# A change to a kernel

A Trainium2 kernel in Tile. Each change is traced through the code before it is run; then its result is given, and at the end why.

## The reference

~~~python
import math
import jax, jax.numpy as jnp
from jax import lax
import numpy as np
D_MODEL = 2048
BATCH = 1
SEQ = 256
DEPTH = 2
MIX_WIDTH = D_MODEL
GLA_HEADS = 8
GLA_DV = (MIX_WIDTH // 2) // GLA_HEADS
GLA_DK = GLA_DV // 2
GLA_GATE_RANK = 16
GLA_GATE_TAU = 16.0
GLA_CHUNK = 64
SB_HEADS = 8
SB_DH = (MIX_WIDTH // 2) // SB_HEADS
SB_BLOCK = 128
D_FF = 4 * D_MODEL
EPS = 1e-6
COL_SIZES = (
    GLA_HEADS * GLA_DK,
    GLA_HEADS * GLA_DK,
    GLA_HEADS * GLA_DV,
    GLA_HEADS * GLA_DV,
    GLA_GATE_RANK,
    SB_HEADS * SB_DH,
    SB_HEADS * SB_DH,
    SB_HEADS * SB_DH,
)
D_IN = sum(COL_SIZES)
COL_SPLITS = tuple(int(v) for v in np.cumsum(COL_SIZES)[:-1])
kernel_name = "hybrid_gla_stickbreaking_parallel_heads"
def rms_norm(x, g):
    xf = x.astype(jnp.float32)
    y = xf * lax.rsqrt(jnp.mean(xf * xf, axis=-1, keepdims=True) + EPS)
    return (y * g.astype(jnp.float32)).astype(x.dtype)
def split_heads(t, n_heads):
    b, s, _ = t.shape
    return t.reshape(b, s, n_heads, -1).transpose(0, 2, 1, 3)
def gla_chunked(q, k, v, log_a):
    b_, h_, t_, dk = q.shape
    dv = v.shape[-1]
    n = t_ // GLA_CHUNK
    f32 = jnp.float32
    q = q.astype(f32).reshape(b_, h_, n, GLA_CHUNK, dk) * (dk ** -0.5)
    k = k.astype(f32).reshape(b_, h_, n, GLA_CHUNK, dk)
    v = v.astype(f32).reshape(b_, h_, n, GLA_CHUNK, dv)
    g = log_a.astype(f32).reshape(b_, h_, n, GLA_CHUNK, dk)
    bcum = jnp.cumsum(g, axis=3)
    b_last = bcum[:, :, :, -1:, :]
    q_e = q * jnp.exp(bcum)
    k_e = k * jnp.exp(-bcum)
    causal = jnp.tril(jnp.ones((GLA_CHUNK, GLA_CHUNK), dtype=bool))
    scores = jnp.einsum('bhncd,bhnsd->bhncs', q_e, k_e)
    scores = jnp.where(causal, scores, 0.0)
    o_intra = jnp.einsum('bhncs,bhnse->bhnce', scores, v)
    k_dec = k * jnp.exp(b_last - bcum)
    u = jnp.einsum('bhncd,bhnce->bhnde', k_dec, v)
    decay = jnp.exp(b_last[:, :, :, 0, :])
    def step(state, inp):
        d, uu = inp
        return d[..., None] * state + uu, state
    s0 = jnp.zeros((b_, h_, dk, dv), f32)
    _, s_prev = lax.scan(step, s0, (jnp.moveaxis(decay, 2, 0), jnp.moveaxis(u, 2, 0)))
    s_prev = jnp.moveaxis(s_prev, 0, 2)
    o_inter = jnp.einsum('bhncd,bhnde->bhnce', q_e, s_prev)
    return (o_intra + o_inter).reshape(b_, h_, t_, dv)
def stick_breaking_attention(q, k, v):
    b_, h_, t_, d = q.shape
    n_blocks = t_ // SB_BLOCK
    qf = q.astype(jnp.float32)
    kf = k.astype(jnp.float32)
    vf = v.astype(jnp.float32)
    scale = 1.0 / math.sqrt(d)
    key_pos = jnp.arange(t_)
    def one_block(i):
        start = i * SB_BLOCK
        qb = lax.dynamic_slice_in_dim(qf, start, SB_BLOCK, axis=2)
        z = jnp.einsum('bhqd,bhkd->bhqk', qb, kf) * scale
        q_pos = start + jnp.arange(SB_BLOCK)
        mask = key_pos[None, :] < q_pos[:, None]
        log_beta = jax.nn.log_sigmoid(z)
        log_1m = jnp.where(mask, jax.nn.log_sigmoid(-z), 0.0)
        suffix = lax.cumsum(log_1m, axis=3, reverse=True) - log_1m
        a = jnp.where(mask, jnp.exp(log_beta + suffix), 0.0)
        return jnp.einsum('bhqk,bhkd->bhqd', a, vf)
    out = lax.map(one_block, jnp.arange(n_blocks))
    return jnp.moveaxis(out, 0, 2).reshape(b_, h_, t_, d)
def hybrid_layer(x, attn_norm, w_in, w_gate_up, b_gate, gla_out_norm,
                 sb_q_norm, sb_k_norm, sb_out_norm, w_o, mlp_norm, w_up, w_down):
    b_, s_, _ = x.shape
    h = rms_norm(x, attn_norm)
    proj = jnp.einsum('bsd,de->bse', h, w_in)
    g_q, g_k, g_v, g_gate, g_lr, s_q, s_k, s_v = jnp.split(proj, COL_SPLITS, axis=-1)
    gate_logits = jnp.einsum('bsr,re->bse', g_lr, w_gate_up) + b_gate
    log_a = jax.nn.log_sigmoid(gate_logits.astype(jnp.float32)) / GLA_GATE_TAU
    o_gla = gla_chunked(split_heads(g_q, GLA_HEADS), split_heads(g_k, GLA_HEADS),
                        split_heads(g_v, GLA_HEADS), split_heads(log_a, GLA_HEADS))
    o_gla = rms_norm(o_gla.transpose(0, 2, 1, 3), gla_out_norm).astype(x.dtype)
    o_gla = o_gla * jax.nn.silu(g_gate.reshape(b_, s_, GLA_HEADS, GLA_DV))
    o_gla = o_gla.reshape(b_, s_, GLA_HEADS * GLA_DV)
    sq = rms_norm(split_heads(s_q, SB_HEADS), sb_q_norm)
    sk = rms_norm(split_heads(s_k, SB_HEADS), sb_k_norm)
    o_sb = stick_breaking_attention(sq, sk, split_heads(s_v, SB_HEADS))
    o_sb = rms_norm(o_sb.transpose(0, 2, 1, 3), sb_out_norm).astype(x.dtype)
    o_sb = o_sb.reshape(b_, s_, SB_HEADS * SB_DH)
    mixed = jnp.concatenate([o_gla, o_sb], axis=-1)
    x = x + jnp.einsum('bse,ed->bsd', mixed, w_o)
    hm = rms_norm(x, mlp_norm)
    up = jnp.square(jax.nn.relu(jnp.einsum('bsd,df->bsf', hm, w_up)))
    return x + jnp.einsum('bsf,fd->bsd', up, w_down)
def setup_inputs(seed: int = 0) -> dict:
    key = jax.random.key(seed)
    ks = jax.random.split(key, 16)
    f32 = jnp.float32
    nrm = lambda k, shape, s: jax.random.normal(k, shape, f32) * s
    gain = lambda k, shape: 1.0 + 0.02 * jax.random.normal(k, shape, f32)
    return {
        "x": jax.random.normal(ks[0], (BATCH, SEQ, D_MODEL), f32),
        "attn_norm": gain(ks[1], (DEPTH, D_MODEL)),
        "w_in": nrm(ks[2], (DEPTH, D_MODEL, D_IN), D_MODEL ** -0.5),
        "w_gate_up": nrm(ks[3], (DEPTH, GLA_GATE_RANK, GLA_HEADS * GLA_DK), GLA_GATE_RANK ** -0.5),
        "b_gate": nrm(ks[4], (DEPTH, GLA_HEADS * GLA_DK), 0.1),
        "gla_out_norm": gain(ks[5], (DEPTH, GLA_DV)),
        "sb_q_norm": gain(ks[6], (DEPTH, SB_DH)),
        "sb_k_norm": gain(ks[7], (DEPTH, SB_DH)),
        "sb_out_norm": gain(ks[8], (DEPTH, SB_DH)),
        "w_o": nrm(ks[9], (DEPTH, MIX_WIDTH, D_MODEL), MIX_WIDTH ** -0.5),
        "mlp_norm": gain(ks[10], (DEPTH, D_MODEL)),
        "w_up": nrm(ks[11], (DEPTH, D_MODEL, D_FF), D_MODEL ** -0.5),
        "w_down": nrm(ks[12], (DEPTH, D_FF, D_MODEL), D_FF ** -0.5),
    }
def reference(x, attn_norm, w_in, w_gate_up, b_gate, gla_out_norm, sb_q_norm,
              sb_k_norm, sb_out_norm, w_o, mlp_norm, w_up, w_down):
    for l in range(DEPTH):
        x = hybrid_layer(x, attn_norm[l], w_in[l], w_gate_up[l], b_gate[l], gla_out_norm[l],
                         sb_q_norm[l], sb_k_norm[l], sb_out_norm[l], w_o[l],
                         mlp_norm[l], w_up[l], w_down[l])
    return x
_drawn_inputs = setup_inputs
def setup_inputs(seed=0):
    import zlib
    import numpy as np
    out = dict(_drawn_inputs(seed))
    spreads = {}
    factors = {'b_gate': 2.973,
     'gla_out_norm': 6.064,
     'sb_q_norm': 7.746,
     'sb_k_norm': 8.0,
     'sb_out_norm': 3.82}
    for name, (base, spread) in spreads.items():
        noise = np.random.default_rng([zlib.crc32(name.encode()), seed]).standard_normal(out[name].shape)
        drawn = base * np.exp(spread * noise) if base else spread * noise
        out[name] = __import__('jax').numpy.asarray(drawn.astype(out[name].dtype))
    for name, factor in factors.items():
        out[name] = (out[name] * factor).astype(out[name].dtype)
    return out
~~~

## The kernel

This version passes the check below. Parts that the changes do not touch are left out, as marked.

~~~python
import heapq
import math
from contextlib import ExitStack, nullcontext
import concourse.bass as bass
import concourse.tile as tile
from concourse import mybir
from concourse._compat import with_exitstack
from concourse.masks import make_identity
F32 = mybir.dt.float32
F32R = mybir.dt.float32r
BF16 = mybir.dt.bfloat16
AF = mybir.ActivationFunctionType
ALU = mybir.AluOpType
AX = mybir.AxisListType
P = 128
EPS = 1e-6
WARM0, WARM1 = 8, 13
T2 = 5
# ... lines 19 to 24 stand in the diff
DEPTH = 2
D = 2048
T = 256
NT = T // P
KT = D // P
# ... lines 30 to 40 left out
class Plan:
# ... lines 42 to 44 left out
    class Hold:
        def __init__(self, kind):
            self.kind = kind
            self.m = None
            self.left = 0
# ... lines 50 to 67 left out
    def add(self, engine, length, fn, *deps, lag=0.0):
        self.pieces.append(Plan.Piece(engine, length, fn, Plan.flat(deps), lag))
        return self.pieces[-1]
# ... lines 71 to 74 left out
    def take(self, kind, piece):
        hold = Plan.Hold(kind)
        piece.takes.append(hold)
        return hold
    def release(self, hold, *pieces):
        for p in Plan.flat(pieces):
            p.frees.append(hold)
            hold.left += 1
# ... lines 83 to 109 left out
        at = dict.fromkeys(self.pieces, 0.0)
# ... lines 111 to 201 left out
):
# ... lines 203 to 205 left out
    def nm(s):
        uid[0] += 1
        return f"{s}_{uid[0]}"
# ... lines 209 to 211 left out
    ppool = ctx.enter_context(tc.tile_pool(name="parts", bufs=4))
    wpool = ctx.enter_context(tc.tile_pool(name="weights", bufs=3, side="right"))
    tpool = ctx.enter_context(tc.tile_pool(name="temps", bufs=2, side="right"))
# ... lines 215 to 217 left out
    def open_scope(space, **want):
# ... lines 219 to 221 left out
        for key, bufs in want.items():
            pools[key] = es.enter_context(
                tc.tile_pool(
                    name=nm(key), bufs=bufs, reuse_waits="tile",
# ... lines 226 to 229 left out
    def act_tile(dt, shape=(P, 4, T)):
        return apool.tile(list(shape), dt, tag="act", name=nm("act"))
    def new_bank(m):
        return pools["m"].tile([P, 512], F32, tag=f"m{m}", name=nm(f"m{m}_"))
# ... lines 234 to 237 left out
    ATT = ("wg", "ident16", "mask16", "tri", "nones", "gmask", "reset", "v4", "lr", "lrT", "ha", "hh", "hl", "hA", "on", "dec", "S", "kdz", "kd", "eg")
    MLP = ("whi5", "dlo", "sxh", "sx", "ts", "raw2")
    MANUAL = {mybir.EngineType.PE, mybir.EngineType.DVE, mybir.EngineType.Activation}
    def tmp(tag, shape, dt=F32, bufs=2):
# ... lines 242 to 247 stand in the diff
        return ap.bitcast(F32)
    nc.scalar.preload_act_table_set("natural_log_exp_and_others")
    ident = cpool.tile([P, P], F32, name="ident")
    make_identity(nc, ident)
    kdz = {}
    kc = {}
# ... lines 254 to 260 stand in the diff
        ):
            kc[key] = tmp(key, shape, dt, bufs=1)
        ident16, mask16, tri, nones, gmask, reset = (
            kc[k] for k in ("ident16", "mask16", "tri", "nones", "gmask", "reset")
        )
        nc.vector.tensor_copy(ident16, ident)
        nc.gpsimd.memset(mask16, 0.0)
        nc.gpsimd.affine_select(
# ... lines 269 to 275 stand in the diff
            base=0, pattern=[[-1, P]], channel_multiplier=1,
        )
        nc.vector.tensor_copy(tri, tri_f)
        nc.gpsimd.memset(nones_f, -1.0)
        nc.vector.tensor_copy(nones, nones_f)
        nc.gpsimd.memset(gmask, 1.0)
        for half in range(2):
            nc.gpsimd.affine_select(
                out=gmask[half * CHUNK : (half + 1) * CHUNK, :],
                in_=gmask[half * CHUNK : (half + 1) * CHUNK, :],
                compare_op=ALU.is_ge, fill=0.0,
                base=0, pattern=[[1, CHUNK]], channel_multiplier=-1,
            )
        nc.gpsimd.memset(reset, 1.0)
        nc.gpsimd.memset(
            reset.rearrange("p (n c) -> p n c", c=CHUNK)[:, :, 0:1], 0.0
        )
        new_kdz()
        kc["lrT"] = tmp("lrT", [RANK + 1, T], bufs=1)
        nc.gpsimd.memset(kc["lrT"], 1.0)
    NA = KT * DEPTH
    NB = NA + 4 * DEPTH
# ... lines 298 to 306 stand in the diff
            )
            cols[key] = (b, r, n)
            r += DEPTH * n
    def turn_gains(b):
        n = (NA, NB)[b]
        pg = ps_tile()
        nc.tensor.transpose(pg[:, :n], graw[b], ident[:n, :n])
        return nc.vector.tensor_copy(gcol[b], pg[:, :n]).ins
    def gain(key, l, k=0):
        b, r0, n = cols[key]
        c = r0 + l * n + k
        return gcol[b][:, c : c + 1]
    def load_gate_up(l):
        kc["wg"] = tmp("wg", [RANK + 1, 512], bufs=1)
# ... lines 321 to 331 stand in the diff
        nc.vector.scalar_tensor_tensor(
# ... lines 333 to 345 left out
    newest = {}
# ... lines 347 to 358 left out
    def inv_rms_parts(ss, n, width):
        v, y, t, t2, rr = stat(n), stat(n), stat(n), stat(n), stat(n)
# ... lines 361 to 370 left out
    class Operand:
        def __init__(self, key):
# ... lines 373 to 375 left out
            self.holds = {}
        def pair(self, i):
            self.t[i] = act_tile(F32R, (P, 2, 2, T))
# ... lines 379 to 382 left out
        def both(self, k):
# ... lines 384 to 397 stand in the diff
            nc.vector.tensor_tensor(e[0][:, 0, :], a11, s, ALU.subtract)
            nc.vector.tensor_tensor(e[0][:, 1, :], a12, e[0][:, 0, :], ALU.subtract)
        def high():
            if e:
                if keep:
                    op.x[i] = act_tile(F32R, (P, 4, 2, P))
                else:
                    op.x[i] = tmp(tag, [P, 3, 2, P], F32R, bufs=len(FAST))
                todo.append((op.x[i], e[0]))
            if i not in op.t:
                todo.append((op.pair(i), t))
            for d, src in todo:
                nc.scalar.activation(d[:, :, 0, :], src, AF.Copy)
        def low():
            for d, src in todo:
                nc.vector.tensor_tensor(d[:, :, 1, :], src, f32(d[:, :, 0, :]), ALU.subtract)
        return sums, high, low
    def operand_parts(op, n, h2, key, l, place):
        i = 2 * n + h2
        got = []
# ... lines 418 to 427 left out
        def high():
            d = op.pair(i)
            for j, (src, g) in enumerate(got):
                his.append(
                    nc.scalar.activation(d[:, j, 0, :], src, AF.Copy, scale=g).ins
                )
        def low():
            d = op.t[i]
            for j, (src, g) in enumerate(got):
# ... lines 437 to 444 stand in the diff
        return turn, high, low, scaled
    turned0 = {}
    def norm_operand(op, n, key, l, between=None):
        both = [operand_parts(op, n, h2, key, l, ps_tile) for h2 in range(2)]
        got = None
        if between:
            for part in both:
                part[0]()
            got = between()
        for h2, (turn, high, low, scaled) in enumerate(both):
            i = 2 * n + h2
            if not between:
                turn()
            high()
            low()
            if fast(i):
                k = FAST.index(i)
                if k % 2 == 0:
                    turned0["t"] = act_tile(F32, (P, 2, 2, T))
# ... lines 464 to 472 stand in the diff
    def new_ssq():
        return spool.tile([P, NT, 4], F32, tag="ssq", name=nm("ssq"), bufs=2)
    def wait_on_x(n):
        pw = ps_tile()
        for _ in range(n):
            nc.tensor.transpose(pw[:, :P], ident, ident)
    def weight_parts(w2d, r0, c0, kt, width, fine=False, halves=1, order=lambda k: None):
# ... lines 480 to 485 left out
        for s in range(2):
            hk = kt // 2
            hi = ppool.tile([P, hk, full], F32R, tag="whi", name=nm("whi"), bufs=4)
            lo = ppool.tile([P, hk, full], F32R, tag="wlo", name=nm("wlo"), bufs=4)
            step = 1 if fine else hk
            for q in range(0, hk, step):
                r = raw[:, s * hk + q : s * hk + q + step, :width]
                h = hi[:, q : q + step, :width]
                dep = order(s * hk + q)
                with tc.issue_after(dep) if dep else nullcontext():
                    newest["hi"] = nc.scalar.activation(h, r, AF.Copy).ins
                with tc.issue_after(st["first"]) if fine else nullcontext():
                    newest["lo"] = nc.vector.tensor_tensor(
                        lo[:, q : q + step, :width], r, f32(h), ALU.subtract
                    ).ins
            yield hi, lo
    def first_unit(op, w2d, c0, width, hooks, order):
        acc = [new_bank(m) for m in (5, 7)]
        ahead = None
        for i in range(4):
            def prep(i):
                return list(weight_parts(
# ... lines 508 to 511 left out
            for s, (whi, wlo) in enumerate(parts):
                for j in range(2):
                    k = 4 * i + 2 * s + j
                    xh, xl = op.parts(k)
                    for tt in range(NT):
# ... lines 517 to 522 left out
                        ).ins
# ... lines 524 to 529 left out
    st = {}
    his = []
    hT = Operand("hT")
    ssq_first = new_ssq()
    load_x(0, parts=2)
    load_gains(0, (("attn", attn_norm, KT),))
    wait_on_x(WARM0)
    st["first"] = norm_operand(hT, 0, "attn", 0, lambda: turn_gains(0))
    wait_on_x(WARM1)
    hooks = {}
    def next_x(n):
        load_x(n)
        with tc.issue_after(st["mm"]):
            norm_operand(hT, n, "attn", 0)
    for n, when in ((1, (0, 0)), (2, (0, 1)), (3, (1, 1))):
        hooks[when] = lambda n=n: next_x(n)
    for n in range(4):
        after((3, 5, 6, 7)[n], lambda n=n: norm_squares(n, ssq_first))
# ... lines 548 to 554 left out
    MM, TR, V2, V1, A2, A1 = 0.227, 0.108, 1.15, 0.61, 1.0, 0.55
# ... lines 556 to 558 left out
    plan = Plan()
    add, aside, take, release = plan.add, plan.aside, plan.take, plan.release
    free = {m: [] for m in range(1, 9)}
    banks = {}
    done, x_done, natural, last = {}, {}, {}, {}
# ... lines 564 to 570 left out
        got = slots[kind]
        before = got[-DEEP[kind]] if len(got) >= DEEP[kind] else []
        got.append([])
        return before, got[-1]
    def lazy(make):
        box = []
        def get():
            if not box:
                box.append(make())
            return box[0]
        return get
    def full_tile():
        return lazy(lambda: act_tile(F32, (P, NT, 512)))
    def combine(dst, a, b, op=ALU.add):
        nc.vector.tensor_tensor(dst, a, b, op)
# ... lines 586 to 592 stand in the diff
            tot = stat(NT)
            box["rr"], box["parts"] = inv_rms_parts(tot, NT, D)
            nc.vector.tensor_reduce(tot, ss(), AX.X, ALU.add)
            box["parts"][0]()
        a = add("DVE", 0.3, total, *deps)
        b = add("ACT", 0.6, lambda: box["parts"][1](), a)
        box["done"] = add("DVE", 0.4, lambda: box["parts"][2](), b)
        return box
    class Unit:
        def __init__(self, l, kind, q=0, n2=0):
            self.l, self.kind, self.q, self.n2 = l, kind, q, n2
        def at(self, *key):
# ... lines 605 to 615 stand in the diff
        if added(u, j) and not by_columns(u, j):
            return ((2, 4, 3, 8),) * 2
        return ((2, 3), (5, 7), (1, 6), (4,)) if is_fast else ((2, 4), (3, 8))
    def weights(u, i):
        if u.kind == "o":
            src = w_o[u.l][2 * i * P : (2 * i + 2) * P, u.n2 * 1024 : (u.n2 + 1) * 1024]
        elif u.kind == "up":
            c0 = u.q * 2048 + u.n2 * 1024
            src = w_up[u.l][2 * i * P : (2 * i + 2) * P, c0 : c0 + 1024]
        elif u.kind in ROWS:
# ... lines 626 to 636 left out
        box = []
        kind = "r" if count["load"] % RAWS >= 3 else "w"
# ... lines 639 to 650 left out
        before, readers = slot(kind)
        piece = add("SP", 2.9, fn, opened["mlp"] if kind == "r" else [], lag=LAND)
        piece.after = before
        return (lambda: box[0]), piece, readers
    def parts(src, readers, deps, n=2, by_dma=False, view=None, cols=None):
        box = {}
        kind = "p"
# ... lines 658 to 665 left out
        before, users = slot(kind)
# ... lines 667 to 697 left out
    def steps(u, op, j, is_fast, r, ld, readers):
# ... lines 699 to 724 left out
        def first():
            box["13"] = tmp("ts", [P, 2, 512], bufs=1)
            ends = r().rearrange("p k (c n) -> p (k c) n", c=2)[:, ::3, :]
            combine(box["13"], ends, w(0, 1)().unsqueeze(1).to_broadcast([P, 2, 512]))
        box = {}
        t13 = add("DVE", V2, first, ld, sums13[-1] if sums13 else [], opened["mlp"])
        t2 = vector(w(0, 1), lambda: box["13"][:, 0, :], w(1, 1), t13)
        sums13.append([])
        low = parts(lambda: row(1), readers, ld)
# ... lines 734 to 745 left out
    def product(m, blocks, box, begin, end):
        if begin:
            banks[m] = new_bank(m)
        for i, (a, c) in enumerate(blocks):
# ... lines 750 to 753 left out
            nc.tensor.matmul(o, ah, lo, start=False, stop=False)
# ... lines 755 to 766 stand in the diff
            "ACT", A1 * (2 if is_fast else 1), lambda: part(1), e,
            opened["mlp"] if is_fast and tag else [],
        )
        if is_fast and tag is None:
# ... lines 771 to 786 stand in the diff
        free[m] = [b, c]
        return c
    def down_tail(u):
        end = u.kind == "down" and u.q == 3 and u.l + 1 == DEPTH
        n2 = u.n2
        x11, x21, x12, x22 = (
            (lambda ap=xb[2 * n2 + c][:, tt, :]: ap) for c in range(2) for tt in range(2)
        )
        box = {}
# ... lines 796 to 805 stand in the diff
            ]
            w = vector(dw, bk(6), dw, c, p[6], op=ALU.subtract)
            a = vector(x12, dw, x12, w, s[0])
# ... lines 809 to 814 stand in the diff
            if end:
                n = 2 * n2 + c
# ... lines 817 to 827 left out
    def up_tail(u):
        box = {}
        into = u.kind not in ROWS
        norm = R[u.l]["up"] if into else R[u.l + 1]["in"]
        holds = {}
        def y(h, tt):
            return lambda: box[h][:, tt, :]
        def copy():
# ... lines 836 to 850 stand in the diff
            box["r", h] = []
# ... lines 852 to 864 left out
        def turn(h):
            op = up.setdefault((u.l, u.q), Operand("up"))
            for i, m in enumerate(((5, 7), (1, 6))[h]):
                def turn_one(i=i, m=m):
                    pt = box["p", h, i] = new_bank(m)
                    for j in range(2):
                        for tt in range(NT):
                            c = (2 * i + j) * P
                            nc.tensor.transpose(
                                pt[:, j * T + tt * P : j * T + (tt + 1) * P],
# ... lines 875 to 881 stand in the diff
                    )
# ... lines 883 to 893 stand in the diff
        order, quick = unit_order(u)
        op = {"o": mixed, "up": hm, "down": up.get((u.l, u.q)), **dict.fromkeys(ROWS, hN)}[u.kind]
        final = u.kind in ("down", "o") and u.n2 == 1 or u.at("up", 3, 1)
        of_pair, uses = {j: 0 for j in order}, []
        for j in order:
            uses.append(step_banks(u, j, j in quick)[of_pair[j]])
# ... lines 900 to 988 left out
    def core(engine, length, fn, *deps, lag=0.0):
        p = add(engine, length, fn, *deps, opened["att"], lag=lag)
        using["att"].append(p)
        return p
# ... lines 993 to 996 left out
    def into_bank(length, fn, *deps):
        box = {}
        def run():
            box["ps"] = new_bank(box["hold"].m)
            fn(box["ps"])
# ... lines 1002 to 1004 left out
    def into(m):
        def place(length, fn, *deps):
            box = {}
            def run():
                box["ps"] = new_bank(m)
                fn(box["ps"])
            return aside(length, run, *deps, free[m]), (lambda: box["ps"]), m
        return place
# ... lines 1013 to 1018 left out
        box = {}
# ... lines 1020 to 1032 left out
    def heads_norm(rows, w, *deps):
        nh = w // P
# ... lines 1035 to 1041 stand in the diff
                nc.vector.tensor_reduce(
                    ss()[:, i * nh : (i + 1) * nh],
# ... lines 1044 to 1050 stand in the diff
                "DVE", 0.15 + w * 1.06e-3,
                lambda i=i, row=row: mul_heads(row(), row(), rr()[:, i * nh : (i + 1) * nh], nh),
                ready,
            )
            for i, (row, _) in enumerate(rows)
# ... lines 1056 to 1064 left out
        a, pt, hold = into_bank(4 * TR, turn, *deps)
# ... lines 1066 to 1074 left out
    def scores(qT, kT, h, *deps):
# ... lines 1076 to 1096 left out
        first = between(1.5, begin, *deps)
# ... lines 1098 to 1142 left out
        was_used.update(ha=[c], hh=[d])
        for hold in z["holds"]:
# ... lines 1145 to 1164 left out
        a, po, hold = into_bank(1.4, outs, *deps)
# ... lines 1166 to 1171 left out
    def to_operand(op, i, o, gcol, turn_in, *deps, sums=False):
# ... lines 1173 to 1177 left out
        box = {}
        a, pt, hold = turn_in(4 * TR, turn, *deps)
# ... lines 1180 to 1186 stand in the diff
        def low():
            d = op.t[i]
            nc.vector.scalar_tensor_tensor(
                d[:, :, 1, :], s(), gcol(), f32(d[:, :, 0, :]), ALU.mult, ALU.subtract
# ... lines 1191 to 1198 stand in the diff
        c = done["o", 0, i] = add("DVE", 0.75, low, b)
        done_with(hold, b, c)
        using["att"].extend((b, c))
        return a
    def attend(l):
# ... lines 1204 to 1212 left out
        def begin():
# ... lines 1214 to 1225 stand in the diff
            add("NONE", 0.0, None, free[m]).gives = [hold]
        got = {}
        nat = {k: full_tile() for k in ("a", "q")}
        holds = {}
        v = {}
        if l == 0:
# ... lines 1232 to 1237 stand in the diff
                nc.vector.scalar_tensor_tensor(
# ... lines 1239 to 1241 left out
            small = R["small"] = core("DVE", 0.6, gains, a)
            release(hold, small)
        def scaled(dst, m, c, w, tt):
            nc.scalar.activation(
                dst()[:, tt, c[0] : c[0] + w], banks[m][:, c[1] : c[1] + w], AF.Copy,
                scale=rst(tt),
            )
# ... lines 1249 to 1282 left out
        def head_group(g):
            first = {}
# ... lines 1285 to 1309 left out
                "DVE", 0.42, lambda: nc.vector.tensor_copy(kc["lrT"][:RANK, :], plr()[:RANK, :T]),
# ... lines 1311 to 1316 left out
        def gates(b, *deps):
            def logits(pl):
                for e in range(2):
                    ee = 2 * b + e
                    nc.tensor.matmul(
                        pl[:, e * T : (e + 1) * T], kc["wg"][:, ee * P : (ee + 1) * P], kc["lrT"],
# ... lines 1323 to 1326 left out
            def logs():
# ... lines 1328 to 1334 stand in the diff
            def least():
                nc.vector.scalar_tensor_tensor(
# ... lines 1337 to 1343 stand in the diff
                        box["c"][:, es], kc["reset"], box["a"][:, es], 0.0, ALU.mult, ALU.add
                    )
            def decays():
                eb, enb, _ = got["e"]
                nc.scalar.activation(fl(eb, b), box["c"], AF.Exp, scale=1.0 / GATE_TAU)
                nc.scalar.activation(fl(enb, b), box["c"], AF.Exp, scale=-1.0 / GATE_TAU)
            def rest():
# ... lines 1351 to 1355 left out
            def decay_rest():
                nc.scalar.activation(fl(got["e"][2], b), box["a"], AF.Exp, scale=1.0 / GATE_TAU)
            def chunk_decay():
                nc.gpsimd.tensor_copy(
                    got["dec"][:, 2 * b : 2 * b + 2, :],
                    got["e"][0][:, 2 * b : 2 * b + 2, :].rearrange(
                        "p e (n c) -> p e n c", c=CHUNK
# ... lines 1363 to 1375 stand in the diff
                for j in range(2):
                    for tt in range(NT):
                        c = (2 * b + j) * P
                        nc.tensor.transpose(
                            pt[:, j * T + tt * P : j * T + (tt + 1) * P],
# ... lines 1381 to 1412 left out
                c = core("DVE", 0.69, lambda bs=bs, pt=pt: nc.vector.tensor_tensor(
                    got["ke"]()[:, bs, :], pt(), got["e"][1][:, bs, :], ALU.mult
                ), a, prev)
# ... lines 1416 to 1418 left out
                d = core("DVE", 0.69, lambda bs=bs, pt=pt: nc.vector.tensor_tensor(
                    got["kd"]()[:, bs, :], pt(), got["e"][2][:, bs, :], ALU.mult
                ), a)
# ... lines 1422 to 1438 left out
        def gla_pair(e, v, vc, *deps):
# ... lines 1440 to 1463 left out
            def carry():
                S = box["S"] = tmp("S", [P, 3, P], bufs=2)
                nc.vector.tensor_copy(S[:, 0, :], pu()[:, :P])
                for n in (1, 2):
                    nc.vector.scalar_tensor_tensor(
                        S[:, n, :], S[:, n - 1, :], got["dec"][:, e, n : n + 1],
# ... lines 1470 to 1476 stand in the diff
                    nc.gpsimd.memset(sc[ps, :, off], 0.0)
            def masked():
                for half in range(2):
                    ps = slice(half * CHUNK, (half + 1) * CHUNK)
                    nc.vector.tensor_tensor(
                        box["sc"][ps, :, ps],
                        psc()[ps, : 4 * CHUNK].rearrange("p (b c) -> p b c", c=CHUNK),
                        kc["gmask"][ps, :].unsqueeze(1).to_broadcast([CHUNK, 4, CHUNK]), ALU.mult,
                    )
# ... lines 1486 to 1491 stand in the diff
                def out(j, tt):
                    return po[:, (2 * j + tt) * P : (2 * j + tt + 1) * P]
                sc, S, z = box["sc"], box["S"], got["z", e // 2]
                for j in range(2):
                    for tt in range(NT):
                        nc.tensor.matmul(
                            out(j, tt), sc[:, 2 * tt + j, :],
# ... lines 1499 to 1501 left out
                for j, n in ((0, 3), (0, 2), (1, 3), (1, 2), (0, 1), (1, 1)):
# ... lines 1503 to 1506 left out
                        start=False, stop=True, skip_group_check=True,
# ... lines 1508 to 1513 stand in the diff
                ons["t", e // 2] = lazy(lambda: act_tile(F32, (P, 2, 512)))
            t = ons["t", e // 2]
            o = lambda: t()[:, e % 2, :]
            b, muls = normed(po, hold, o, a, ons.get(("copy", e - 1)) if e % 2 else [])
            if e % 2 == 0:
                ons["hold", e // 2] = take("act", b)
# ... lines 1520 to 1522 left out
        def gate(g, y, done_of, hold):
            ends = []
# ... lines 1525 to 1532 stand in the diff
                def least(gx=gx, box=box):
                    nc.vector.scalar_tensor_tensor(
# ... lines 1535 to 1540 stand in the diff
                )
# ... lines 1542 to 1547 stand in the diff
                def gated(o=o, hp=hp):
                    o4 = o().rearrange("p (h t d) -> p h t d", h=2, t=NT)
                    for tt in range(NT):
                        c = hp * 2 * P
# ... lines 1552 to 1555 left out
                        )
# ... lines 1557 to 1563 stand in the diff
            if kind == "ua":
                def low_rank(tt, m):
                    if tt == 0:
                        got["lr"] = tmp("lr", [P, NT, RANK], bufs=1)
# ... lines 1568 to 1629 left out
    mixed = hm = None
    up = {}
    before = [add("PE", 12 * MM, None) for _ in range(5)]
# ... lines 1633 to 1650 left out
    def run_units(units, was):
        after_tail = None
        for u in units:
# ... lines 1654 to 1658 left out
            if u.at("o", 0, 1):
                ss = lazy(new_ssq)
                R[u.l]["up"] = norm_end(ss, [squares(n, ss) for n in range(4)])
            if u.at("down", 3, 1) and u.l + 1 < DEPTH:
                ss = lazy(new_ssq)
                R[u.l + 1]["in"] = norm_end(ss, [squares(n, ss) for n in range(4)])
    run_units([Unit(-1, k) for k in ROWS], None)
    for l in range(DEPTH):
        mixed, hm = Operand("mixed"), Operand("hm")
# ... lines 1668 to 1671 left out
        units = [Unit(l, "o", 0, n2) for n2 in range(2)]
        units += [Unit(l, k, q, n2) for q in range(4) for k in ("up", "down") for n2 in range(2)]
        if l + 1 < DEPTH:
            hN = Operand("hT")
# ... lines 1676 to 1682 stand in the diff
]
_OUTS = [((1, 256, 2048), "float32")]
def build(shapes):
# ... lines 1686 to 1690 left out
    for name in _INS:
        shape, dtype = shapes[name]
        args.append(
            nc.dram_tensor(
# ... lines 1695 to 1697 left out
    for i, (shape, dtype) in enumerate(_OUTS):
        dt = _mybir.dt.from_np(_np.dtype(dtype))
        args.append(nc.dram_tensor(f"out_{i}_dram", shape, dt, kind="ExternalOutput").ap())
# ... lines 1701 to 1710 left out
~~~

## The check

Each version is built for the chip and then run in the instruction-level simulator with its race detector on. The run must end, and the outputs must be finite and agree with the reference within bounds. A version can fail by a data race, a semaphore race, a deadlock, NaN or inf, wrong values, a read of memory that it has not written, or a refusal by the build. The simulator fills memory that was never written with NaN and refuses most reads of bytes that still belong to an earlier tile. Tile gives a tile its slot at its first write; tiles of one tag take their slots in the order in which the code first writes them, while other ready work may be reordered; a deadlock over slots is found when the kernel is built. The race detector takes semaphore waits and drains, with what follows from them, as order. Queue order serves between TensorE's matmuls and transposes, except in the row-tile case below; on another engine it does not order a compute instruction's write after an earlier compute instruction's read, whatever the distance. It also counts as data races, when nothing orders them, two engines on one PSUM bank and 32-partition quadrant, reads included; two matmuls from different row tiles of one tiling mode into one bank and quadrant; and two Pool instructions in which different Q7 cores both read or both write the same 16 partitions, the cores being counted from each operand's start partition. A wait on an engine's compute instruction covers its earlier compute instructions. Most reads of SBUF or PSUM bytes last written under another tensor's name are refused, padding included.

## Change 1, to the kernel above

~~~diff
--- before.py
+++ after.py
@@ -19,6 +19,11 @@
 STEPS = [0, 0, 1, 1, 1, 2, 3, 1, 3, 2, 3, 3, 4, 4, 5, 5, 6, 5, 5, 6, 6, 6, 7, 7]
 FAST = (1, 3, 5, 6)
 ADDED = (2, 7)
+STEPSO = [4, 5, 0, 5, 4, 6, 6, 0, 0, 1, 0, 1, 1, 7, 2, 1, 7, 3, 2, 3]
+STEPSP = [4, 4, 0, 0, 0, 5, 0, 1, 1, 5, 1, 1, 6, 2, 6, 2, 3, 2, 3, 3, 3, 2, 7, 7]
+FASTO = (0, 1, 2, 3)
+FASTO0 = (0, 1)
+ADDEDO = (5, 7)
 ROWS = ("iv", "ik", "qk")
 BIG = ("up", "down") + ROWS
 ACTS = 17
@@ -242,6 +247,13 @@
         pool = pools["att"] if tag in ATT else pools["mlp"] if tag in MLP else tpool
         return pool.tile(list(shape), dt, tag=tag, name=nm(tag), bufs=bufs)
     open_scope("psum", m=1)
+    turn_of = [0]
+    def t2_tile(hold=None, shape=(P, 512)):
+        if hold is None:
+            m = turn_of[0] = (turn_of[0] + 1) % T2
+        else:
+            m = hold.m
+        return tpool.tile(list(shape), F32, tag=f"t2_{m}", name=nm("t"), bufs=1)
     def stat(n):
         return spool.tile([P, n], F32, tag=f"st{n}", name=nm("st"))
     def f32(ap):
@@ -254,7 +266,7 @@
     def new_kdz():
         kdz["t"] = tmp("kdz", [P, 3, 512], bufs=1)
         nc.gpsimd.memset(kdz["t"], 0.0)
-    def build_constants():
+    def build_constants(holds):
         for key, shape, dt in (
             ("ident16", (P, P), BF16), ("mask16", (P, P), BF16), ("tri", (P, P), F32R),
             ("nones", (P, P), F32R), ("gmask", (P, CHUNK), F32), ("reset", (P, T), F32),
@@ -269,7 +281,7 @@
             out=mask16, in_=mask16, compare_op=ALU.is_gt, fill=NEG,
             base=0, pattern=[[1, P]], channel_multiplier=-1,
         )
-        tri_f, nones_f = (tmp("t2", [P, 512], bufs=T2)[:, :P] for _ in range(2))
+        tri_f, nones_f = (t2_tile(hold)[:, :P] for hold in holds)
         nc.gpsimd.memset(tri_f, -1.0)
         nc.gpsimd.affine_select(
             out=tri_f, in_=tri_f, compare_op=ALU.is_ge, fill=0.0,
@@ -298,9 +310,9 @@
     graw = {}
     gcol = [cpool.tile([P, NA], F32, name="gcol_a"), cpool.tile([P, NB], F32, name="gcol_b")]
     cols = {}
-    def load_gains(b, srcs):
+    def load_gains(b, srcs, hold=None):
         r = 0
-        graw[b] = tmp("t2", [P, 512], bufs=T2)[: (NA, NB)[b], :P]
+        graw[b] = t2_tile(hold)[: (NA, NB)[b], :P]
         for key, src, n in srcs:
             nc.sync.dma_start(
                 graw[b][r : r + DEPTH * n, :], src.rearrange("l (k p) -> (l k) p", p=P)
@@ -321,11 +333,11 @@
         nc.sync.dma_start(kc["wg"][0:RANK], w_gate_up[l])
         nc.sync.dma_start(kc["wg"][RANK : RANK + 1], b_gate[l : l + 1, :])
     gqk = cpool.tile([P, DEPTH], F32, name="gqk")
-    def load_small():
+    def load_small(hold):
         load_gains(1, (
             ("sq", sb_q_norm, 1), ("sk", sb_k_norm, 1), ("mlp", mlp_norm, KT),
             ("gla", gla_out_norm, 1), ("so", sb_out_norm, 1),
-        ))
+        ), hold)
     def finish_small():
         turn_gains(1)
         rq, rk = cols["sq"][1], cols["sk"][1]
@@ -384,14 +396,14 @@
             return self.t[k // 2][:, k % 2].rearrange("p a t -> p (a t)")
     def fast(i):
         return i in FAST
-    def forms(op, i, t, tag):
+    def forms(op, i, t, tag, hold):
         keep = tag is None
         e = []
         todo = []
         def sums():
             a11, a21, a12, a22 = (t[:, k, r * P : (r + 1) * P] for k in range(2) for r in range(2))
             n = 4 if keep else 3
-            e.append(tmp("t2", [P, 512], bufs=T2)[:, : n * P].rearrange("p (k c) -> p k c", c=P))
+            e.append(t2_tile(hold)[:, : n * P].rearrange("p (k c) -> p k c", c=P))
             s = e[0][:, 3, :] if keep else a21
             nc.vector.tensor_tensor(e[0][:, 2, :], a21, a11, ALU.subtract)
             nc.vector.tensor_tensor(s, a21, a22, ALU.subtract)
@@ -437,8 +449,8 @@
                 nc.vector.scalar_tensor_tensor(
                     d[:, j, 1, :], src, g, f32(d[:, j, 0, :]), ALU.mult, ALU.subtract
                 )
-        def scaled(t=None):
-            t = tmp("t2", [P, 2, T], bufs=T2) if t is None else t
+        def scaled(t=None, hold=None):
+            t = t2_tile(hold, (P, 2, T)) if t is None else t
             for j, (src, g) in enumerate(got):
                 nc.scalar.activation(t[:, j, :], src, AF.Copy, scale=g)
             return t
@@ -464,9 +476,9 @@
                 turned0[i] = turned0["t"][:, k % 2]
                 after(1, lambda scaled=scaled, i=i: scaled(turned0[i]))
         return got
-    def norm_squares(n, ssq):
+    def norm_squares(n, ssq, hold=None):
+        junk = t2_tile(hold)
         for tt in range(NT):
-            junk = tmp("t2", [P, 512], bufs=T2)
             nc.scalar.activation(
                 junk, xb[n][:, tt, :], AF.Square, accum_out=ssq[:, tt, n : n + 1]
             )
@@ -586,7 +598,10 @@
     def vector(dst, a, b, *deps, op=ALU.add):
         return add("DVE", V1, lambda: combine(dst(), a(), b(), op), *deps)
     def squares(n, ss):
-        return add("ACT", 2 * A1, lambda: norm_squares(n, ss()), x_done[n])
+        p = add("ACT", 2 * A1, lambda: norm_squares(n, ss(), hold), x_done[n])
+        hold = take("t2", p)
+        release(hold, p)
+        return p
     def norm_end(ss, *deps):
         box = {}
         def total():
@@ -605,11 +620,10 @@
             return (self.kind, self.q, self.n2) == key
     def unit_order(u):
         if u.kind == "o":
-            pairs = ((4, 5, 6, 7, 0, 1, 2, 3), (4, 5, 6, 0, 7, 1, 2, 3))[u.n2]
-            return [j for j in pairs for _ in range(4 if j < 2 else 2)], (0, 1)
+            return (STEPSO, STEPSP)[u.n2], (FASTO0, FASTO)[u.n2]
         return STEPS, FAST
     def added(u, j):
-        return u.kind in BIG and j in ADDED
+        return j in (ADDEDO if u.kind == "o" else ADDED)
     def by_columns(u, j):
         return added(u, j) and j == unit_order(u)[0][-1]
     def step_banks(u, j, is_fast):
@@ -755,12 +769,12 @@
             nc.tensor.matmul(o, al, h, start=False, stop=end and i + 1 == len(blocks))
     def bk(m):
         return lambda: banks[m]
-    def made(op, i, get, tag, first):
-        box = []
-        is_fast = fast(i) if op.key != "mixed" else i < 2
+    def made(op, i, get, tag, first, *source):
+        box, holds = [], []
+        is_fast = i in (FASTO if op.key == "mixed" else FAST)
         def part(k):
             if not box:
-                box.extend(forms(op, i, get(), tag))
+                box.extend(forms(op, i, get(), tag, holds[0] if holds else None))
             box[k]()
         e = add("DVE", 1.25, lambda: part(0), first) if is_fast else first
         b = add(
@@ -771,16 +785,22 @@
             op.holds["x", i] = take("act", b)
         if ("t", i) not in op.holds:
             op.holds["t", i] = take("act", b)
-        return e, add("DVE", 1.1 if is_fast else V1, lambda: part(2), b)
+        low = add("DVE", 1.1 if is_fast else V1, lambda: part(2), b)
+        if is_fast:
+            holds.append(take("t2", e))
+        for hold in (*holds, *source):
+            release(hold, low)
+        return e, low
     def turned(n, h2, m, op, key, l, tag):
         turn, high, low, scaled = operand_parts(op, n, h2, key, l, lambda: new_bank(m))
         i = 2 * n + h2
         a = add("PE", 4 * TR, turn, x_done[n], free[m])
         if fast(i):
             box = []
-            b = add("ACT", A1, lambda: box.append(scaled()), a)
+            b = add("ACT", A1, lambda: box.append(scaled(hold=hold)), a)
+            hold = take("t2", b)
             free[m] = [b]
-            return made(op, i, lambda: box[0], tag, b)[1]
+            return made(op, i, lambda: box[0], tag, b, hold)[1]
         b = add("ACT", A1, high, a)
         op.holds["t", i] = take("act", b)
         c = add("DVE", 1.0, low, b)
@@ -796,10 +816,11 @@
         def dw():
             return box["w"]
         def copy():
-            box["w"] = tmp("t2", [P, 512], bufs=T2)
+            box["w"] = t2_tile(box["hold"])
             nc.scalar.activation(box["w"], banks[1], AF.Copy)
         def sums(p):
             c = add("ACT", A1, copy, p[1])
+            box["hold"] = take("t2", c)
             s = [
                 vector(x12, bk(5), x12, p[5]), vector(x22, bk(5), x22, p[5]),
                 vector(x11, bk(1), x11, p[1]),
@@ -809,6 +830,7 @@
             v = vector(dw, bk(7), dw, a, p[7])
             b = vector(x21, x21, dw, v, op=ALU.subtract)
             d = vector(x22, dw, x22, v, s[1])
+            release(box["hold"], b, d)
             free.update({5: s[:2], 1: [c, s[2]], 6: [w], 7: [v]})
             box["s"] = (s[2], b, a, d)
         def store(c, tt):
@@ -836,15 +858,17 @@
             box[0], box[1] = act_tile(F32, (P, NT, 512)), act_tile(F32, (P, NT, 512))
             nc.scalar.activation(box[0][:, 0, :], banks[1], AF.Copy)
         def new_dw():
-            box["w"] = tmp("t2", [P, 512], bufs=T2)
+            box["w"] = t2_tile(box["hold"])
             combine(box["w"], banks[6], box[0][:, 0, :], ALU.subtract)
         def sums(p):
             c = add("ACT", A1, copy, p[1])
             holds.update((h, take("act", c)) for h in range(2))
             w = add("DVE", V1, new_dw, c, p[6])
+            box["hold"] = take("t2", w)
             a = vector(y(1, 0), bk(5), lambda: box["w"], w, p[5])
             b = vector(y(0, 1), bk(7), lambda: box["w"], w, p[7])
             d = vector(y(1, 1), bk(5), y(0, 1), b, p[5])
+            release(box["hold"], a, b)
             free.update({1: [c], 6: [w], 5: [a, d], 7: [b]})
             box["s"] = (c, b, a, d)
         def half(h, p):
@@ -875,7 +899,7 @@
                                 box[h][:, tt, c : c + P], ident,
                             )
                 def square(i=i):
-                    box["t", h, i] = tmp("t2", [P, 2, T], bufs=T2)
+                    box["t", h, i] = t2_tile(box["hold", h, i], (P, 2, T))
                     nc.scalar.activation(
                         box["t", h, i].rearrange("p j t -> p (j t)"),
                         box["p", h, i], AF.Square,
@@ -883,11 +907,12 @@
                 a = add("PE", 4 * TR, turn_one, box["r", h], free[m])
                 release(holds[h], a)
                 sq = add("ACT", A1, square, a, box.get("sq"))
+                box["hold", h, i] = take("t2", sq)
                 box["sq"] = sq
                 free[m] = [sq]
                 pair = 4 * u.n2 + 2 * h + i
                 done["down", u.q, pair] = made(
-                    op, pair, lambda i=i: box["t", h, i], "sx", sq
+                    op, pair, lambda i=i: box["t", h, i], "sx", sq, box["hold", h, i]
                 )[1]
         return sums, half, turn
     def big_unit(u, was, tail, after_tail):
@@ -1035,7 +1060,8 @@
         ss = lazy(lambda: stat(len(rows) * nh))
         got = []
         for i, (row, dep) in enumerate(rows):
-            sq = lazy(lambda: tmp("t2", [P, 512], bufs=T2))
+            hold = Plan.Hold("t2")
+            sq = lazy(lambda hold=hold: t2_tile(hold))
             def square(row=row, sq=sq):
                 nc.scalar.activation(sq()[:, :w], row(), AF.Square)
             def total(i=i, sq=sq):
@@ -1044,7 +1070,9 @@
                     sq()[:, :w].rearrange("p (h d) -> p h d", d=P), AX.X, ALU.add,
                 )
             a = core("ACT", 0.2 + w * 8.3e-4, square, dep, *deps)
+            a.takes.append(hold)
             got.append(core("DVE", 0.14 + w * 1.06e-3, total, a))
+            release(hold, got[-1])
         rr, ready = inv_rms(ss, len(rows) * nh, P, got)
         return [
             core(
@@ -1180,7 +1208,7 @@
         def s():
             return pt().rearrange("p (h t) -> p h t", t=T)
         def scaled():
-            box["t"] = tmp("t2", [P, 2, T], bufs=T2)
+            box["t"] = t2_tile(box["hold"], (P, 2, T))
             nc.scalar.activation(box["t"], s(), AF.Copy, scale=gcol())
         def high():
             nc.scalar.activation(op.pair(i)[:, :, 0, :], s(), AF.Copy, scale=gcol())
@@ -1191,8 +1219,9 @@
             )
         if sums:
             b = add("ACT", 0.68, scaled, a)
+            box["hold"] = take("t2", b)
             done_with(hold, b)
-            done["o", 0, i] = made(op, i, lambda: box["t"], "sx", b)[1]
+            done["o", 0, i] = made(op, i, lambda: box["t"], "sx", b, box["hold"])[1]
             return a
         b = add("ACT", 0.68, high, a)
         op.holds["t", i] = take("act", b)
@@ -1214,12 +1243,16 @@
             open_scope("sbuf", att=1)
             load_gate_up(l)
             if l == 0:
-                load_small()
+                load_small(small_hold)
         o = add("NONE", 0.0, begin, using["mlp"])
+        small_hold = take("t2", o) if l == 0 else None
         using["att"] = []
         opened["att"] = [o]
         landed = add("NONE", 0.0, None, add("NONE", 0.0, None, o, lag=6.0))
-        consts = core("DVE", 0.9, build_constants, lag=9.0)
+        consts = core("DVE", 0.9, lambda: build_constants(spare), lag=9.0)
+        spare = [take("t2", consts) for _ in range(2)]
+        for hold in spare:
+            release(hold, consts)
         for m in (2, 4, 3, 8):
             hold = Plan.Hold("bank")
             hold.m = m
@@ -1232,6 +1265,7 @@
             a, pg, hold = into_bank(0.15, lambda pg: nc.tensor.transpose(
                 pg[:, :NB], graw[1], ident[:NB, :NB]
             ), landed)
+            release(small_hold, a)
             def gains():
                 nc.vector.tensor_copy(gcol[1], pg()[:, :NB])
                 rq, rk = cols["sq"][1], cols["sk"][1]
@@ -1328,7 +1362,7 @@
                 if b == 0:
                     got["e"] = [tmp("eg", [P, 4, T], bufs=3) for _ in range(3)]
                     got["dec"] = tmp("dec", [P, 4, 4], bufs=1)
-                box["a"] = tmp("t2", [P, 512], bufs=T2)
+                box["a"] = t2_tile(box["ha"])
                 nc.scalar.activation(box["a"], pl(), AF.Abs)
                 nc.scalar.activation(box["a"], box["a"], AF.Exp, scale=-1.0)
                 nc.scalar.activation(box["a"], box["a"], AF.Ln, bias=1.0)
@@ -1337,7 +1371,7 @@
                     box["a"], pl(), 0.0, box["a"], ALU.min, ALU.subtract
                 )
             def scan():
-                box["c"] = tmp("t2", [P, 512], bufs=T2)
+                box["c"] = t2_tile(box["hc"])
                 for e in range(2):
                     es = slice(e * T, (e + 1) * T)
                     nc.vector.tensor_tensor_scan(
@@ -1363,13 +1397,17 @@
                     )[:, :, :, CHUNK - 1],
                 )
             c = core("ACT", 1.85, logs, a)
+            box["ha"] = take("t2", c)
             c = core("DVE", 0.69, least, c)
             release(hold, c)
             c = core("DVE", 1.4, scan, c)
+            box["hc"] = take("t2", c)
             d = core("ACT", 1.27, decays, c)
-            r = core("DVE", 0.7, rest, c)
-            r = core("ACT", 0.63, decay_rest, r)
+            last_read = core("DVE", 0.7, rest, c)
+            r = core("ACT", 0.63, decay_rest, last_read)
             k = core("POOL", 0.5, chunk_decay, d)
+            release(box["hc"], d, last_read)
+            release(box["ha"], r)
             return d, r, k
         def turn_qk(src, b, ready, *deps):
             def turn(pt):
@@ -1470,7 +1508,7 @@
                         pu()[:, n * P : (n + 1) * P], ALU.mult, ALU.add,
                     )
             def clear():
-                sc = box["sc"] = tmp("t2", [P, 512], bufs=T2).rearrange("p (b c) -> p b c", c=P)
+                sc = box["sc"] = t2_tile(box["hold"]).rearrange("p (b c) -> p b c", c=P)
                 for half in range(2):
                     ps = slice(half * CHUNK, (half + 1) * CHUNK)
                     off = slice((1 - half) * CHUNK, (2 - half) * CHUNK)
@@ -1486,6 +1524,7 @@
             s = core("DVE", 1.3, carry, a, got["dec", e // 2], was_used.get(("S", e % 2)))
             release(hold, s)
             x = core("POOL", 0.65, clear, c)
+            box["hold"] = take("t2", x)
             y = core("DVE", 0.9, masked, c, x, consts)
             release(chold, y)
             def outs(po):
@@ -1508,6 +1547,7 @@
                     )
             a, po, hold = into_bank(2.0, outs, s, y)
             was_used["S", e % 2] = [a]
+            release(box["hold"], a)
             release(holds["z", e // 2], a)
             release(holds["ke"], c)
             if e % 2 == 0:
@@ -1525,8 +1565,9 @@
             for tt in range(NT):
                 gx = lambda tt=tt: y()[:, tt, :]
                 box = []
-                def logs(gx=gx, box=box):
-                    box.append(tmp("t2", [P, 512], bufs=T2))
+                th = Plan.Hold("t2")
+                def logs(gx=gx, box=box, th=th):
+                    box.append(t2_tile(th))
                     nc.scalar.activation(box[0], gx(), AF.Abs)
                     nc.scalar.activation(box[0], box[0], AF.Exp, scale=-1.0)
                     nc.scalar.activation(box[0], box[0], AF.Ln, bias=1.0)
@@ -1535,6 +1576,7 @@
                         box[0], gx(), 0.0, box[0], ALU.min, ALU.subtract
                     )
                 a = add("ACT", 3 * 0.62, logs, done_of[tt], done_of)
+                a.takes.append(th)
                 b = add("DVE", 0.68, least, a)
                 c = add(
                     "ACT", 0.62, lambda box=box: nc.scalar.activation(box[0], box[0], AF.Exp), b,
@@ -1542,6 +1584,7 @@
                 ends.append(add(
                     "DVE", 0.68, lambda gx=gx, box=box: combine(gx(), gx(), box[0], ALU.mult), c,
                 ))
+                release(th, ends[-1])
             for hp in range(2):
                 e = 2 * g + hp
                 o, muls, ohold = ons[e]
@@ -1557,7 +1600,7 @@
                 a = add("DVE", 0.85, gated, ends, muls)
                 release(hold, a)
                 release(ohold, to_operand(
-                    mixed, e, o, lambda: gain("gla", l), into((5, 7)[hp]), a, sums=e < 2
+                    mixed, e, o, lambda: gain("gla", l), into((5, 7)[hp]), a, sums=e in FASTO
                 ))
         for (kind, g), bs in zip(kinds, ms):
             p = narrow(l, c0[kind] + 512 * g, wide.get(kind, 512), bs)
@@ -1676,7 +1719,7 @@
             units += [Unit(l, k) for k in ROWS]
         run_units(units, None)
     with tc.manual_schedule(engines=MANUAL):
-        plan.run({"bank": [], "act": range(ACTS - 11)})
+        plan.run({"bank": [], "act": range(ACTS - 11), "t2": range(T2)})
 _INS = [
     "x", "attn_norm", "w_in", "w_gate_up", "b_gate", "gla_out_norm", "sb_q_norm",
     "sb_k_norm", "sb_out_norm", "w_o", "mlp_norm", "w_up", "w_down",
~~~

### Trace

1. The diff, in order.
- Constants: `STEPSO`, `STEPSP`, `FASTO`, `FASTO0`, `ADDEDO` for the `o` units.
- `t2_tile`: tag `t2` with five buffers becomes tags `t2_0` to `t2_4` with one buffer each, picked by rotation or by `hold.m`.
- `build_constants`, `load_gains`, `load_small`, `forms`, `scaled`, `norm_squares`: each receives a hold, and `junk` is now one tile for both `tt`.
- `squares`, `made`, `turned`, `down_tail`, `up_tail`, `heads_norm`, `to_operand`, `attend`, `gates`, `gla_pair`, `gate`: holds of kind "t2" taken and released.
- `unit_order`, `added`: new step lists, and added products for kind `o`.
- `sums=e in FASTO`: four mixed operands go through `made` instead of two.
- `plan.run`: gains `"t2": range(T2)`.

2. Space and legality of the new tile. Each tile is 512 fp32, or 2 × 256 fp32, which is 2048 bytes per partition. Five tags with one buffer give 10240 bytes, equal to one tag with five buffers. A `(P, 2, T)` tile has the same size as a `(P, 512)` tile. No new engine instruction appears; operands keep dtype and memory. Space does not grow here.

3. Rotation before the plan. `turn_of[0]` starts at 0, so the first call without a hold gives slot 1, then 2, 3, 4, 0, 1. These calls are `load_gains(0, ...)` and `norm_squares(n, ssq_first)`. The plan then starts with slots 0 to 4 free, though earlier tiles may still be read. Is that unsafe? The slot is still a Tile tag with one buffer, so the next tile of that tag waits for the accesses of the former one. All former uses were written in code before `plan.run`. Closed.

4. `norm_squares`: `junk` is written at `tt=0` and again at `tt=1`, both by ScalarE into one tile. Only `accum_out` is used afterwards, at distinct columns `ssq[:, tt, n : n + 1]`. The double write is of one tile on one in-order queue, and Tile tracks it. Closed.

5. Late names. In `squares`, the lambda reads `hold`, assigned on the next line; the lambda runs in `plan.run`, after assignment. `turned` does the same. In `attend`, `spare` is assigned after `consts` is added, and `small_hold` after `o`. In `heads_norm`, `lambda hold=hold` binds per row; in `gate`, `th=th` binds per `tt`. In `up_tail`, `box["hold", h, i]` is keyed by both loop variables and `square(i=i)` binds `i`, while `h` is the argument of `turn`. No stale binding.

6. Are holds freed before the last reader?
- `gates`: `box["a"]` is written by `logs`, `least` and `rest`, read by `scan`, and `decay_rest` reads it last; `release(box["ha"], r)`, with `r` being `decay_rest`. `box["c"]` is read by `decays` and by `rest`; released by `d, last_read`. The name `r` was reused, and `last_read` now keeps the middle piece.
- `gla_pair`: `sc` is written by `clear` on GpSimd and `masked` on VectorE, read by the matmuls in `outs`; released by `a`.
- `down_tail`: `dw` is written by `copy`, `w` and `v`, and read by `a`, `b`, `d`; `v` depends on `a`, so `release(box["hold"], b, d)` covers it.
- `up_tail`: `w` is read by `a` and `b`; `d` uses `y(0, 1)`. Released by both readers.
- `made`: `t` and `e[0]` are read in `high` and `low`; both are released by `low`, which depends on `b`.
- `graw[1]` is read by the transpose in piece `a`; released there. The constants are made and consumed inside `consts`.
Even an early release would only reorder issue, since Tile still adds the slot wait. Closed.

7. Order lists. `STEPSO` has 20 entries: 0 and 1 four times, and 2, 3, 4, 5, 6, 7 twice. With `FASTO0 = (0, 1)`, `step_banks` gives four entries for fast pairs and two for others, so `uses.append(step_banks(...)[of_pair[j]])` stays in range if `of_pair` counts visits. `STEPSP` has 24: 0 to 3 four times, 4 to 7 twice, with `FASTO` = 0 to 3. Counts agree. For added pairs: in `STEPSO` neither 5 nor 7 is last, so both use `((2, 4, 3, 8),) * 2`; in `STEPSP` 7 is last, so `by_columns` holds and it uses (2, 4) then (3, 8). Each non-fast pair therefore reaches the four banks 2, 4, 3, 8 in two steps, one way or the other.

8. Is the data for a fast pair there? In unit n2=0, pairs 2 and 3 are plain and need `op.t`; in n2=1 they are fast and need `op.x`. `made` with tag "sx" fills `op.x[i]`, and `if i not in op.t` appends `op.pair(i)`. Both halves are written by `high` and `low`. `done["o", 0, i]` is the `low` piece. So both forms exist before either unit. `is_fast = i in (FASTO if op.key == "mixed" else FAST)` agrees for 0 to 3.

9. Slots of "sx": `bufs=len(FAST)` is 4, and the mixed operand now takes four of these. The next takers are the `up` pairs 1, 3, 5, 6, whose writes come after an `up` unit that depends on `hm`, which depends on the `o` results. The four slots are read in `o` before that. No cycle.

10. Pairs 2 and 3 formerly ran `using["att"].extend((b, c))`; this now does not happen for them. Could the MLP scope open over live attention memory? Their pieces touch the PSUM bank `pt`, `t2` tiles, gains in `cpool`, act tiles and "sx". None of the tags in `ATT` is among these. Their write of "sx" waits on `opened["mlp"]`. Closed.

11. Hold-and-wait over five slots. Each mixed fast pair takes a source hold at `scaled` and a second at `e`; both last until `low`, which waits for `b`, which waits for `opened["mlp"]`. Four pairs could ask for 8 slots with 5 available. Pairs 0 and 1 can hold 4, and pair 2's source the fifth. The MLP opening waits for pieces in `using["att"]`. If an attention piece, such as `square` in `heads_norm`, still needs a t2 slot then, the plan could stop. Pieces of `gate` use `add`, not `core`, so they are not in that list, and each `th` is freed by its own chain. Whether stick-breaking norms come after the gates depends on the `kinds` order and on the scheduler body, which are left out. The deciding lines are not printed; no printed line shows the cycle. Once the MLP scope opens, `low` frees two slots at a time; with four sources held one slot remains for an `e`.

12. Other chains: two `gates` calls need at most 4 slots (`ha`, `hc` each). In `up_tail`, four sources plus one `e` make 5, and the plain sources need no second slot, so they drain. `squares`, `consts` and each `th` release without a further take. These progress.

13. `FASTO` for `o` adds "ts" sums: `t13` carries `opened["mlp"]` and the chain `sums13[-1]`, so the single "ts" buffer is ordered. The `o` weights have shape 256 × 1024, as for `up`, so the rearrangement `p k (c n)` with c=2 fits. The rest of `steps` is left out.

14. Weighing: the riskiest new access is the t2 pool under the four mixed fast pairs, with a possible stop at build time if attention work still needs a slot. The printed lines close the reuse itself by Tile's slot wait and by releases placed on last readers. Values, shapes and bank counts agree. The forecast is a pass, with a slot deadlock as the main alternative.

Verdict before the run: it passes the check (chance of passing: 71 in 100).

### Result

The version gave wrong values.

~~~text
output 0 (1, 256, 2048): relative error 3.213e-01 (under 2e-2 is asked for); farthest at (0, 229, 218): -8.341192245483398 for 5.852563858032227
~~~

## Trying a fix

The relative error of 3.213e-01, farthest at (0, 229, 218), points to wrong arithmetic, not missing data. With tag `"sx"`, `keep` is false, so `forms` sets `s = a21` and writes `a21 - a22` over that block of its source `t`. `high` and `low` then build `op.t[i]` from this altered source: it holds a11, a21 - a22, a12, a22. That suits the fast products only. Change 1 sends mixed pairs 2 and 3 there by `sums=e in FASTO`, while `FASTO0 = (0, 1)` still makes them plain when `n2` is 0. Those plain products need a21, so half of the output columns gain a wrong term. Step 8 took `op.t` for an intact operand. A repair must use one form per mixed pair in both units. Keeping `a21` would need a fourth block in `"sx"` and a reader in left-out lines; fast steps in both units need neither.

~~~diff
--- before.py
+++ after.py
@@ -20,8 +20,6 @@
 FAST = (1, 3, 5, 6)
 ADDED = (2, 7)
-STEPSO = [4, 5, 0, 5, 4, 6, 6, 0, 0, 1, 0, 1, 1, 7, 2, 1, 7, 3, 2, 3]
-STEPSP = [4, 4, 0, 0, 0, 5, 0, 1, 1, 5, 1, 1, 6, 2, 6, 2, 3, 2, 3, 3, 3, 2, 7, 7]
+STEPSO = [4, 4, 0, 0, 0, 5, 0, 1, 1, 5, 1, 1, 6, 2, 6, 2, 3, 2, 3, 3, 3, 2, 7, 7]
 FASTO = (0, 1, 2, 3)
-FASTO0 = (0, 1)
 ADDEDO = (5, 7)
 ROWS = ("iv", "ik", "qk")
@@ -621,5 +619,5 @@
     def unit_order(u):
         if u.kind == "o":
-            return (STEPSO, STEPSP)[u.n2], (FASTO0, FASTO)[u.n2]
+            return STEPSO, FASTO
         return STEPS, FAST
     def added(u, j):
~~~

Pairs 0 to 3 are now fast in both `o` units, matching the altered block in `op.t`; pairs 4 to 7 stay plain in both. The 24-entry list is the one already used for `n2` of 1, with four visits per fast pair and two per other, so bank counts hold. No tag or buffer is added. The remaining risk is the plan: the first unit now has four more steps and another order right after attention, which could stop over slots, or hide a second fault. Chance of passing: 80 in 100.

The patched version passed the check.

The run confirms that the output agrees with the reference once mixed pairs 0 to 3 are fast in both `o` units; it was not run on a chip. The lines that pick the blocks for plain and fast products are left out, so that plain products need a21 and fast ones its altered form is inferred; the pass bears it out. The patch cures the fault and gives up the plain steps of pairs 2 and 3 at `n2` 0, with their 20-entry order. "A repair must use one form" is too strong, and so is "would need a fourth block in `"sx"`": `forms` prints a four-block `act_tile` for a `tag` of None. Its reader was a guess at left-out lines.

## Why change 1 failed

The rule is in the code: a source on which `sums` of `forms` has run with a tag serves fast products alone, since its second block has been rewritten. Before the change `i < 2` and `sums=e < 2` sent only mixed pairs 0 and 1 there, and `(0, 1)` made exactly those fast in both `o` units. It is plain arithmetic, so a chip would give the same wrong values.

The wrong block is the first K tile of each pair, tokens 128 to 255, for output columns 0 to 1023. Later stages can spread the error across columns; the layer's attention is causal, so none of it runs back to earlier tokens.

The trace in hindsight. Step 8 put the right question and closed it wrongly: "So both forms exist before either unit." It checked that `op.t` is written, not what value it holds. The choice `else a21` is printed as a context line in the `forms` hunk, and `to_operand` passes `"sx"`. Comparing these with pairs 2 and 3 being plain at n2=0 shows the fault.

Step 6 checked when `t` is released, not that `sums` rewrites it. Its last claim, that an early release would only reorder issue, is also too strong: with one buffer per tag, a new tile written in the code ahead of the old tile's last reader can leave a slot wait that never ends, which the build reports as a deadlock. No release here is early, so nothing came of it. Step 14's "Values, shapes and bank counts agree" is false as to the values.

Step 11's slot deadlock did not occur: the version built and ran to wrong values, and the patched version, with the same four mixed fast pairs, passed.

To carry over. When a change makes an operand fast in one unit and plain in another, check whether the preparation of the fast form alters the source in place before the plain form is built from it.
